# A change to a kernel

A Trainium2 kernel in raw Bass. Each change is traced through the code before it is run; then its result is given, and at the end why.

## The inputs

From the reference program:

~~~python
D_MODEL = 1024
BATCH = 1
SEQ = 1024
DEPTH = 1
CHUNK = 64
BLOCK_Q = 128
N_BRANCH = 4
HEAD_DIM = 64
BRANCH_HEADS = 4
BRANCH_WIDTH = BRANCH_HEADS * HEAD_DIM
LRU_WIDTH = BRANCH_WIDTH
LRU_BLOCKS = BRANCH_HEADS
LRU_BLOCK = LRU_WIDTH // LRU_BLOCKS
LRU_C = 8.0
CONV_W = 4
SB_HEADS = BRANCH_HEADS
SB_WIDTH = BRANCH_WIDTH
GDN_HEADS = BRANCH_HEADS
GDN_WIDTH = BRANCH_WIDTH
RW_HEADS = BRANCH_HEADS
RW_WIDTH = BRANCH_WIDTH
W_LORA = 32
A_LORA = 32
G_LORA = 64
RW_LN_EPS = 64e-5
FFN_DIM = 2816
FFN_CONV_W = 3
EPS = 1e-6
LRU_IN = (LRU_WIDTH, LRU_WIDTH)
SB_IN = (SB_WIDTH, SB_WIDTH, SB_WIDTH)
GDN_IN = (GDN_WIDTH, GDN_WIDTH, GDN_WIDTH, GDN_WIDTH, GDN_HEADS, GDN_HEADS)
RW_IN = (RW_WIDTH, RW_WIDTH, RW_WIDTH, W_LORA, A_LORA, G_LORA)
MIXER_IN = (sum(LRU_IN), sum(SB_IN), sum(GDN_IN), sum(RW_IN))
IN_DIM = sum(MIXER_IN)
kernel_name = "hybrid_gated_parallel_mixer_trunk"
~~~

The reference program's inputs, by name, type and shape:

~~~text
x: float32 [1, 1024, 1024]
c: float32 [1, 1024]
norm1_g: float32 [1, 1024]
norm2_g: float32 [1, 1024]
final_g: float32 [1024]
w_ada: float32 [1, 1024, 6144]
b_ada: float32 [1, 6144]
w_in: float32 [1, 1024, 3208]
lru_conv_w: float32 [1, 4, 256]
lru_conv_b: float32 [1, 256]
lru_w_r: float32 [1, 4, 64, 64]
lru_b_r: float32 [1, 256]
lru_w_i: float32 [1, 4, 64, 64]
lru_b_i: float32 [1, 256]
lru_lambda: float32 [1, 256]
gdn_conv_w: float32 [1, 4, 768]
gdn_a_log: float32 [1, 4]
gdn_dt_bias: float32 [1, 4]
gdn_norm_g: float32 [1, 64]
rw_mu: float32 [1, 896]
rw_w0: float32 [1, 256]
rw_w_up: float32 [1, 32, 256]
rw_a0: float32 [1, 256]
rw_a_up: float32 [1, 32, 256]
rw_g_up: float32 [1, 64, 256]
rw_k_k: float32 [1, 256]
rw_k_a: float32 [1, 256]
rw_r_k: float32 [1, 4, 64]
rw_ln_g: float32 [1, 256]
rw_ln_b: float32 [1, 256]
w_branch: float32 [1, 4, 256, 1024]
w_gate: float32 [1, 4, 1024, 1024]
b_gate: float32 [1, 4, 1024]
w_out: float32 [1, 1024, 1024]
ffn_w_gate: float32 [1, 1024, 2816]
ffn_w_up: float32 [1, 1024, 2816]
ffn_conv_w: float32 [1, 3, 2816]
ffn_w_down: float32 [1, 2816, 1024]
~~~

## The kernel

This version passes the check below. Parts that the changes do not touch are left out, as marked.

~~~python
from contextlib import ExitStack
import numpy as np
import concourse.bass as bass
from concourse import mybir
F32 = mybir.dt.float32
F32R = mybir.dt.float32r
ALU = mybir.AluOpType
ACT = mybir.ActivationFunctionType
P = 128
D = 1024
S = 1024
KT = D // P
# ... lines 13 to 24 left out
U_MIX, U_BR, U_OUT, U_FFN = 26, 58, 62, 70
UNITS = U_FFN + 2 * FT + 4 * NG + 2
OUT_ORDER = [0, 1, 2, "gate", 3, 4, "up", 5, 6, 7]
OUT_POS = {m: U_OUT + p for p, m in enumerate(OUT_ORDER)}
# ... lines 29 to 34 left out
JOBS_AHEAD = 8
PAIRS = len(SB_STEPS) // 2
SIGS = []
for _p in range(PAIRS):
    _base = SIGS[-1] if SIGS else 0
    _two = SB_STEPS[2 * _p][0] >= 4
    SIGS += [_base + (6 if _two else 2), _base + (8 if _two else 4)]
LRU_JOBS = [range(0, 2), range(2, 5), range(5, JOBS_AHEAD)]
RAW_AHEAD = 6
RAW_PER_BLOCK = (3, 3, 3, 3, 3, 3, 4, 4)
JOBS, UNIT, U_KIND = [], {}, []
_q = 0
for _i in range(NB):
    _first = RAW_AHEAD if _i == 0 else _q % 2
    _end = _q + RAW_PER_BLOCK[_i] + (RAW_AHEAD if _i == 0 else 0)
    _jobs = ([("raw", _q + _k) for _k in range(_first)] + [("mix", _k) for _k in range(4)]
             + [("raw", _k) for _k in range(_q + _first, _end)])
    _at = 0
    JOBS.append([])
    for _kind, _k in _jobs:
        _unit = ("raw", _k // 2) if _kind == "raw" else ("mix", _i, _k // 2)
        if _unit not in UNIT:
            UNIT[_unit] = U_MIX + len(U_KIND)
            U_KIND.append(_unit)
        _at += 24 if _kind == "raw" else 30
        JOBS[_i].append((_kind, _k, UNIT[_unit], _at))
    _q = _end
# ... lines 62 to 71 stand in the diff
_INV_T = ["rw_Ym", "gd_Ym", "rw_T", "gd_T", "rw_TT", "gd_TT"]
_SUM = ["rw_s", "gd_s", "rw_Yd", "gd_Yd"]
EVENTS = {
    "products": (["rw_p4", "rw_p6", "rw_p5", "rw_p7", "rw_p8", "rw_p3", "rw_r1", "gd_g3", "gd_g4", "gd_g5", "gd_g6"]
                 + _INV_P * 4 + ["inv_Y", "inv_ZT", "r3"]
                 + ["ws"] + _SUM + ["+rw_p2", "ws", "+gd_g1"] + _SUM + ["+gd_g2", "rw_m1", "gd_m", "rw_m2"]),
    "functions": (["rw_tokVA", "rw_tokBK", "rw_x", "gd_eg", "uw"]
                  + ["+rw_sq", "+rw_ex", "+rw_ex", "+rw_ex", "+rw_dec", "+gd_sq", "+gd_bb", "+rw_ln", "+rw_rn"]
                  + ["+gd_ln", "+gd_rn", "rw_y", "gd_y2", "+gd_dt", "gd_lno", "gd_rno", "rw_y2", "rw_lno", "rw_rno"]),
    "values": (["rw_akt", "rw_akt", "rw_ltr", "rw_ltr", "rw_ltr", "rw_bon", "rw_T", "gd_kb", "gd_tok", "gd_tok", "gd_ltr", "gd_qkt", "gd_T"]
               + _INV_T * 2 + _INV_T[:2] + ["+rw_kkr", "+rw_gs", "+rw_gs"] + _INV_T[2:] + _INV_T
               + ["rw_Ym", "gd_Ym", "+rw_gm", "+rw_k2", "rw_TT", "gd_TT"]
               + ["new_u", "+rw_bonp"] + ["rw_S"] * 4 + ["gd_S"] * 4
               + ["+rw_ar", "+rw_ar", "+rw_km", "new_u", "+rw_bm", "+rw_tl", "+rw_tl"] + ["rw_S"] * 4 + ["gd_S"] * 4
               + ["+gd_kn", "+gd_kq", "+gd_dtm", "rw_yc", "gd_o", "rw_o"]),
}
ORDER = {}
for _group, _labels in EVENTS.items():
    ORDER[_group] = [(_l[1:], 0) for _l in _labels if _l[0] == "+"]
    for _i in range(NB):
        ORDER[_group] += [(_l[1:], _i + 1) if _l[0] == "+" else (_l, _i) for _l in _labels if _l[0] != "+" or _i < NB - 1]
PAR = {}
_n = 0
for _name, _w in (("n1", 8), ("n2", 8), ("nf", 8), ("b_ada", 48), ("lru_cw", 8), ("lru_cb", 2), ("lru_br", 2),
                  ("lru_bi", 2), ("lru_lam", 2), ("gdn_cw", 24), ("rw_mu", 7), ("rw_w0", 2), ("rw_a0", 2),
                  ("rw_kk", 2), ("rw_ka", 2), ("rw_rk", 2), ("rw_lng", 2), ("rw_lnb", 2), ("b_gate", 32),
                  ("ffn_cw", 66), ("gdn_ng", 1), ("alog", 4), ("dtb", 4)):
# ... lines 99 to 106 left out
def mask_table():
# ... lines 108 to 113 left out
    for s in (1, 2, 4, 8, 16, 32):
        t[f"lv{s}"] = (r // (2 * s) == c // (2 * s)) & (r % (2 * s) >= s) & (c % (2 * s) < s)
# ... lines 116 to 121 left out
def program(nc, a, out):
    ctx = ExitStack()
    with ctx:
# ... lines 125 to 129 left out
        def sem(name):
            name = group_of.get(name, name)
            if name not in sems:
                sems[name] = ctx.enter_context(nc.semaphore(name))
            return sems[name]
# ... lines 135 to 177 left out
        gb = [gbank[:, i, :] for i in range(4)]
        mb = [mbank[:, i, :] for i in range(4)]
# ... lines 180 to 199 left out
        rw, gd = {}, {}
        def rooms(table, prefix, *entries):
            for n_, c_ in entries:
                table[n_] = room(prefix + n_, c_)
        pblk = room("pblk", P_EARLY * P)
        rooms(rw, "rw_", *((n_, 256) for n_ in ("gs", "gm", "ex0", "exn", "kkr", "t1", "rn")))
# ... lines 206 to 217 left out
        rooms(gd, "gd_", *((n_, 256) for n_ in ("qd", "eg", "vb", "kbe", "kd", "qkt", "TT", "o", "y2", "rno")))
# ... lines 219 to 240 left out
        def halves(ap, s_, upper):
            return ap.rearrange("p (n w c) -> p w n c", w=2, c=s_)[:, upper]
        vtok = fa[:, 10:12, :].rearrange("p t s -> p (t s)")
        SQ, ACC, RSTD = 16, 18, 19
        G = [flat[:, 8 * S + s_ * (S + 2):8 * S + (s_ + 1) * (S + 2)] for s_ in range(2)]
# ... lines 246 to 251 left out
        def _(sp):
            def unit(name, row, slot, u, cols=KT * P):
                if not (isinstance(u, int) and u < 2):
                    sp.wait_ge(sem("w_split"), u - 1)
                sp.dma_start(w_raw[:, slot, 0:cols], a[name][row]).then_inc(sem(f"w_in{slot}"), 16)
# ... lines 257 to 260 left out
            for k in range(KT):
                sp.dma_start(fa[:, k, :], a["xT"][k]).then_inc(sem(f"x_in{k}"), 16)
                if k < 2:
                    unit("w_in", k, k, k)
# ... lines 265 to 272 left out
            for u in range(2, 4):
                unit("w_in", u, u % 2, u)
# ... lines 275 to 287 left out
            with sp.Fori(0, 3) as i:
                for s in range(2):
                    unit("w_in", i * 2 + (4 + s), s, i * 2 + (4 + s))
# ... lines 291 to 296 left out
            for u in range(10, 26):
                unit("w_in", u, u % 2, u)
            def gate_unit(kind, *which):
                u = UNIT[(kind, *which)]
                if kind == "raw":
                    unit("w_gate", which[0], u % 2, u)
                else:
                    unit("w_mix", 2 * which[0] + which[1], u % 2, u, W_COLS)
# ... lines 305 to 314 left out
            def block_out(i):
                sp.wait_ge(sem("gated"), i * 4 + 4)
# ... lines 317 to 331 left out
                        gate_unit("mix", i + 1, n)
                    block_out(i)
                    gz_in(i + 1)
            def o_in(n):
                sp.dma_start(o_room[n], o_scr[2 * n:2 * n + 2, :, 0:O_COLS].rearrange("t p c -> p t c")).then_inc(sem(f"o_in{n}"), 16)
            sp.wait_ge(sem("block_stored"), 48 * (NB - 1))
            sp.wait_ge(sem("pblk_read"), NB)
            o_in(0)
            sp.wait_ge(sem("rw_p3"), at("rw_p3", NB - 1))
            o_in(1)
            unit("w_branch", 0, 0, U_BR)
            def gate_in(pair, s_):
                sp.dma_start(fa[:, GATE_TILE + s_, :], sig_scr[pair, s_ % 2]).then_inc(sem(f"sig_in{s_}"), 16)
            sp.wait_ge(sem("r3"), at("r3", NB - 1))
            sp.wait_ge(sem("sig_stored"), 64 * (NB - 1))
            for s_ in range(4):
                if s_ == 2:
                    sp.wait_ge(sem("gated"), 4 * NB)
                gate_in(s_ // 2, s_)
            sp.dma_start(fa[:, 4:7, :], mix_scr[4:7].rearrange("t p c -> p t c")).then_inc(sem("mix_in1"), 16)
            sp.wait_ge(sem("o_lo"), 2)
            sp.dma_start(fa[:, 0:4, :], mix_scr[0:4].rearrange("t p c -> p t c")).then_inc(sem("mix_in0"), 16)
            unit("w_branch", 1, 1, U_BR + 1)
            unit("w_branch", 2, 0, U_BR + 2)
            for un in range(1, 4):
                for s_ in range(4):
                    sp.wait_ge(sem("mixed"), 4 * un + s_ - 3)
# ... lines 359 to 368 stand in the diff
            with sp.Fori(0, (UNITS - U_OUT) // 2 - 1) as i:
                for n in range(2):
                    unit("w_tail", i * 2 + (2 + n), n, i * 2 + (U_OUT + 2 + n))
            for n in range(2 * KT):
                hf, k = divmod(n, KT)
                sp.wait_ge(sem("out_done"), n + 1)
                sp.dma_start(out[k][:, hf * HALF:(hf + 1) * HALF], fa[:, k, hf * HALF:(hf + 1) * HALF]).then_inc(sem("stored"), 16)
            sp.wait_ge(sem("stored"), 32 * KT)
        @block.gpsimd
        def _(pool):
            pool.memset(zero[:], 0.0).then_inc(sem("zero_set"), 1)
            pool.memset(eps[:, 0:1], EPS).then_inc(sem("zero_set"), 1)
            pool.memset(eps[:, 1:2], RW_LN_EPS).then_inc(sem("zero_set"), 1)
            pool.memset(lora[:], 0.0).then_inc(sem("zero_set"), 1)
            pool.memset(state[:], 0.0).then_inc(sem("zero_set"), 1)
            pool.wait_ge(sem("zero_set"), 5)
            def split(u, slot, landed, cols=KT * P, used=None, to=None):
                raw = w_raw[:, slot, 0:cols]
                hi, lo = to or (w_hi[:, slot, 0:cols], w_lo[:, slot, 0:cols])
                pool.wait_ge(sem(f"w_in{slot}"), landed)
                if used:
                    pool.wait_ge(*used)
                elif not (isinstance(u, int) and u < 2):
                    pool.wait_ge(sem("gb2_full"), u - 1)
                w = cols // 4
                pieces = [slice(n * w, (n + 1) * w) for n in range(4)]
                for c in pieces:
# ... lines 396 to 424 left out
            for un in range(4):
                to = None if un < 2 else (h_hi[:, 4 + un, :], h_lo[:, 4 + un, :])
                split(U_BR + un, un % 2, 16 * ((U_BR + un) // 2 + 1), used=(sem("gb2_full"), min(U_BR - 1 + un, U_BR)), to=to)
# ... lines 428 to 449 left out
        def _(pe):
# ... lines 451 to 457 left out
            def gemm(bank, slot, hf, rhs_hi, rhs_lo, ks, first=0, last=None, off=0):
                last = 3 * ks if last is None else last
                for q in range(first, last):
# ... lines 461 to 492 left out
            def in_job(j, first=0, last=None):
                u, hf = 10 + j // 2, j % 2
                if first == 0:
                    pe.wait_ge(sem("w_split"), u + 1)
                    pe.wait_ge(sem(f"gb{2 * hf}_read"), u)
                mm = gemm(2 * hf, u % 2, hf, h_hi, h_lo, KT, first, last)
# ... lines 499 to 560 left out
            def gates(i, upto):
                while at_mm[i] < upto:
                    kind, k, u, end = next(job for job in JOBS[i] if job[3] > at_mm[i])
# ... lines 564 to 575 left out
                    else:
                        if q == 24 and i * 4 + k == 0:
                            for nm, c_ in (("lru_hi", 2), ("lru_lo", 2), ("sb_hi", 8), ("sb_lo", 8)):
                                pe.wait_ge(sem(nm), c_)
                        elif q == 24:
                            pe.wait_ge(sem("gated"), i * 4 + k)
# ... lines 582 to 651 left out
            for i in range(NB):
# ... lines 653 to 655 left out
                def heads(bank, lhs, rhs, signal=None, off=0, first=None):
                    for h in range(4):
                        hc = slice(h * 64, h * 64 + 64)
                        for c in chunks:
                            mm = pe.matmul(mb[bank][c, off + h * 64:off + h * 64 + 64], lhs[c, hc],
                                           m_("ident")[c, c] if rhs is None else rhs[c, hc],
                                           start=True if first is None else first and h == 0, stop=True,
                                           skip_group_check=first is not None)
                    if signal:
                        mm.then_inc(done(signal, i), 1)
                def scores(b0, key, both, signal):
                    for h in range(4):
                        r, t = 64 * (h % 2), h // 2
                        for c in chunks:
                            out_ = mb[b0 + h % 2][c, 0:256].rearrange("p (w t n) -> p w t n", w=2, t=2)[:, :, t, :]
                            rhs = both[r:r + 64, t * 256:(t + 1) * 256].rearrange("p (w n) -> p w n", w=2)[:, :, c]
                            last = pe.matmul(out_, key[r:r + 64, t * P + c.start:t * P + c.stop], rhs, start=True, stop=True)
# ... lines 673 to 738 left out
                def inv_product(bank, lhs, rhs, h, src, dst, s_=None, upper=0):
                    hc = slice(h * 64, h * 64 + 64)
                    o_, r_ = bank[dst, hc], rhs[src, hc]
                    if s_:
                        o_, r_ = halves(o_, s_, upper), halves(r_, s_, upper)
                    return pe.matmul(o_, lhs[src, hc], r_, start=True, stop=True)
                for lv in range(5):
                    size = 2 << lv
                    wide = None if lv == 0 else size
                    pe.wait_ge(sem("gd_T"), at("gd_T", i, lv + 1))
# ... lines 749 to 754 left out
                    gates(i, FILL_INV[lv])
                    pe.wait_ge(sem("gd_Ym"), at("gd_Ym", i, lv + 1))
                    if lv:
                        pe.wait_ge(sem("gd_TT"), at("gd_TT", i, lv))
                    if lv < 4:
# ... lines 760 to 765 left out
                    for h in range(4):
                        for n_, b_ in enumerate((rw, gd)):
                            bank = mb[2][:, 256 * n_:256 * n_ + 256]
# ... lines 769 to 772 left out
                def u_bank(e, par_):
                    return mb[2 if e == par_ else 1]
                for nm, off, b_, rhs, key in (("rw", 0, rw, rw["x"], rw["tokVA"][:, 256:512]), ("gd", 256, gd, gd["vb"], gd["kbe"])):
                    pe.wait_ge(sem("gd_TT"), at("gd_TT", i, 5))
                    for h in range(4):
                        u_ = 256 + off // 2 + h // 2 * 64
                        for c in chunks:
                            pe.matmul(u_bank(h % 2, c.start // 64)[c, u_:u_ + 64], b_["TT"][c, h * 64:h * 64 + 64], rhs[c, h * 64:h * 64 + 64],
                                      start=nm == "rw" and h < 2, stop=True, skip_group_check=True)
                    for h in range(4):
                        r, o_ = 64 * (h % 2), off // 2 + h // 2 * 64
                        for c, bank in zip(chunks, (0, 3)):
                            last = pe.matmul(mb[bank][r:r + 64, o_:o_ + 64], key[c, h * 64:h * 64 + 64],
                                             b_["TT"][c, h * 64:h * 64 + 64], start=True, stop=True)
                last.then_inc(done("r3", i), 1)
                gates(i, FILL_STATE[0])
                def from_state(par_):
                    R = slice(64 * par_, 64 * par_ + 64)
                    if par_:
                        pe.wait_ge(sem("gd_S"), at("gd_S", i, 4))
                    elif i:
                        pe.wait_ge(sem("gd_S"), at("gd_S", i - 1))
                    else:
                        pe.wait_ge(sem("zero_set"), 5)
                    if par_ == 0:
                        pe.wait_ge(sem("uw"), at("uw", i))
                    if par_:
                        pe.wait_ge(sem("gd_Yd"), at("gd_Yd", i, 1))
                    for nm, st, yb in (("gd", 1, 3), ("rw", 0, 2)):
                        for t in range(2):
                            y_ = slice(t * P + 64 * par_, t * P + 64 * par_ + 64)
                            for r in (0, 64):
                                q_ = ar_i[r:r + 64, t * 256 + P + 64 * par_:t * 256 + P + 64 * par_ + 64] if nm == "rw" else gd["qd"][r:r + 64, y_]
                                pe.matmul(mb[yb][r:r + 64, y_], state[r:r + 64, st, t, r:r + 64], q_,
                                          start=nm == "gd" and par_ == 0 and t == 0, stop=True, skip_group_check=True)
                    for st in range(2):
                        for t in range(2):
                            w_, u_ = par_ * 256 + st * P + t * 64, 256 + st * P + t * 64
                            for e, r in enumerate((0, 64)):
                                last = pe.matmul(u_bank(e, par_)[R, u_:u_ + 64], uw[r:r + 64, w_:w_ + 64], state[r:r + 64, st, t, r:r + 64],
                                                 start=False, stop=True, skip_group_check=True)
                    last.then_inc(done("ws", i), 1)
                def to_state(par_):
# ... lines 816 to 830 stand in the diff
                            for lhs, rhs in terms:
                                for r in (0, 64):
                                    hc, c = slice(t * P + r, t * P + r + 64), t * P + 64 * par_
                                    last = pe.matmul(mb[yb][r:r + 64, c:c + 64], lhs[R, hc], rhs[R, hc], start=False, stop=True,
                                                     skip_group_check=True)
                        last.then_inc(done(f"{nm}_Yd", i), 1)
                from_state(0)
                gates(i, FILL_STATE[1])
                to_state(0)
                if i < NB - 1:
                    key_norm(i + 1)
                gates(i, FILL_STATE[2])
                from_state(1)
                if i < NB - 1:
                    gd_norm(i + 1)
                gates(i, FILL_STATE[3])
                to_state(1)
                if i < NB - 1:
                    gd_sums(i + 1)
                gates(i, FILL_STATE[4])
                pe.wait_ge(sem("rw_y"), at("rw_y", i))
                pe.wait_ge(sem("gd_S"), at("gd_S", i, 8))
                pe.matmul(mb[0][:, 0:256], m_("bd"), rw["y"], start=True, stop=True).then_inc(done("rw_m1", i), 1)
                pe.wait_ge(sem("gd_y2"), at("gd_y2", i))
                pe.matmul(mb[1][:, 0:256], m_("bd"), gd["y2"], start=True, stop=True).then_inc(done("gd_m", i), 1)
                gates(i, FILL_STATE[5])
                pe.wait_ge(sem("rw_y2"), at("rw_y2", i))
                pe.matmul(mb[0][:, 256:512], m_("bd"), rw["y2"], start=True, stop=True).then_inc(done("rw_m2", i), 1)
                gates(i, FILL_STATE[6])
            pe.wait_ge(sem("gated"), 4 * NB)
            for hf in range(2):
                pe.wait_ge(sem(f"gb{2 * hf}_read"), U_BR)
            def branch_product(t):
                m, br = divmod(t, 2)
                un, c = m // 2, m % 2 * 512 + br * 256
                hi, lo = (w_hi[:, un, :], w_lo[:, un, :]) if un < 2 else (h_hi[:, 4 + un, :], h_lo[:, 4 + un, :])
                if t % 4 == 0:
                    pe.wait_ge(sem("w_split"), U_BR + 1 + un)
                if t < 2:
                    pe.wait_ge(sem("o_lo"), 3 + br)
                else:
                    pe.wait_ge(sem("gated"), 4 * NB + t - 1)
                for hf in range(2):
                    for k in range(2):
                        for which in range(3):
                            w = (lo if which == 2 else hi)[:, c + k * P:c + (k + 1) * P]
                            r = ra[:, 4 * br + (2 if which == 1 else 0) + k, hf * HALF:(hf + 1) * HALF]
                            mm = pe.matmul(gb[2 * br + hf], w, r, start=(k == 0 and which == 0), stop=(k == 1 and which == 2))
                mm.then_inc(sem("br_full"), 1)
            def first_out_tile(k):
                if k == 0:
                    pe.wait_ge(sem("w_split"), OUT_POS[0] + 1)
                    pe.wait_ge(sem("rw_rno"), at("rw_rno", NB - 1))
                    pe.wait_ge(sem("rw_o"), at("rw_o", NB - 1))
                pe.wait_ge(sem("mixed_lo"), k + 1)
                for hf in range(2):
                    for which in range(3):
                        w = (w_lo if which == 2 else w_hi)[:, 0, k * P:(k + 1) * P]
                        r = (h_lo if which == 1 else h_hi)[:, k, hf * HALF:(hf + 1) * HALF]
                        mm = pe.matmul(mb[hf], w, r, start=(k == 0 and which == 0), stop=(k == KT - 1 and which == 2))
                    if k == KT - 1:
# ... lines 892 to 900 stand in the diff
                for hf in range(2):
                    if m == 1:
                        pe.wait_ge(sem("gated"), 6 * NB)
                    else:
                        pe.wait_ge(sem("x1"), m * 2 + hf - 3)
                    gemm(2 * hf + slot, slot, hf, h_hi, h_lo, KT).then_inc(sem("half_done"), 1)
            for m in range(1, KT - 1):
                out_unit(m, m % 2)
            def sum_over_channels(hf):
                pe.wait_ge(sem("sq_added"), KT - 1 + hf)
                pe.matmul(mb[hf], m_("ones"), fa[:, ACC, hf * HALF:(hf + 1) * HALF], start=True,
                          stop=True).then_inc(sem("sq_summed"), 1)
            pe.wait_ge(sem("w_split"), OUT_POS[KT - 1] + 1)
            for hf in range(2):
                pe.wait_ge(sem("x1"), 2 * (KT - 1) + hf - 3)
                gemm(2 * hf + 1, 1, hf, h_hi, h_lo, KT, 0, 12)
                if hf == 1:
                    sum_over_channels(0)
                gemm(2 * hf + 1, 1, hf, h_hi, h_lo, KT, 12, 24).then_inc(sem("half_done"), 1)
            def ffn_tile(t, u):
                for up in range(2):
                    pe.wait_ge(sem("w_split"), u + (1 + up))
                    for hf in range(2):
                        pe.wait_ge(sem("up_read" if up else "gate_read"), t * 2 + (hf - 1))
                        gemm(2 * hf + up, up, hf, h_hi, h_lo, KT).then_inc(sem("half_done"), 1)
            def first_tile():
                for hf in range(2):
                    pe.wait_ge(sem("x1"), 2 * KT - 1 + hf)
                    for k in range(KT):
# ... lines 930 to 932 left out
                        for up, s_ in enumerate(FIRST_SLOT.values()):
                            for which in range(3):
                                w = ra[:, s_ + (4 if which == 2 else 0), k * P:(k + 1) * P]
# ... lines 936 to 998 left out
        def _(act):
# ... lines 1000 to 1010 left out
            act.preload_act_table_set("natural_log_exp_and_others")
# ... lines 1012 to 1039 left out
            def in_read(j):
# ... lines 1041 to 1044 left out
                elif u < 19:
# ... lines 1046 to 1184 left out
            act.preload_act_table_set("natural_log_exp_and_others")
# ... lines 1186 to 1229 left out
            for i in range(NB):
                ahead = i < NB - 1
                late = LATE_MIX[i]
                f_state = FILL_OF[i][3]
                mixes = [n for n, job in enumerate(JOBS[i]) if job[0] == "mix"]
                raws = [(job[1], job[3]) for job in JOBS[i][mixes[-1] + 1:]]
                def raw_gates(lo, hi):
                    for q, end in raws:
                        if lo < end <= hi:
                            gate_raw(q)
                def gate_sig(job):
                    n, hf = divmod(job, 2)
                    act.wait_ge(sem(f"gb{2 * hf}_full"), UNIT[("mix", i, n)] + 1)
                    if i * 4 + job:
                        act.wait_ge(sem("gated"), i * 4 + job)
                    act.activation(sig, gb[2 * hf], ACT.Sigmoid, bias=pc("b_gate", 8 * n + i)).then_inc(sem(f"gb{2 * hf}_read"), 1)
                def last_o_hi(n, made, o_):
                    act.wait_ge(sem(made), at(made, NB - 1))
                    act.activation(ra[:, 4 * n:4 * n + 2, O_COLS:], t2(o_), ACT.Copy).then_inc(sem("o_hi"), 1)
                act.wait_ge(sem("rw_p4"), at("rw_p4", i))
                act.activation(rw["tokVA"], mb[3], ACT.Copy).then_inc(done("rw_tokVA", i), 1)
                act.wait_ge(sem("rw_p5"), at("rw_p5", i))
                act.activation(rw["tokBK"], mb[2], ACT.Copy).then_inc(done("rw_tokBK", i), 1)
                if i == 0:
                    gate_raw(4)
                act.wait_ge(sem("rw_r1"), at("rw_r1", i))
                act.activation(rw["x"], mb[3][:, 0:256], ACT.Copy).then_inc(done("rw_x", i), 1)
                act.wait_ge(sem("gd_g3"), at("gd_g3", i))
                act.activation(gd["eg"], gb[3][:, 0:256], ACT.Exp).then_inc(done("gd_eg", i), 1)
# ... lines 1259 to 1273 stand in the diff
                else:
                    act.wait_ge(sem("gb1_full"), 4 * NB)
                    for n in range(2):
                        act.wait_ge(sem(f"o_in{n}"), 16)
                        act.activation(ra[:, 4 * n:4 * n + 2, 0:O_COLS], o_room[n], ACT.Copy).then_inc(sem("o_hi"), 1)
                raw_gates(0, f_state[2])
                if ahead:
                    prep_gd_root(i + 1)
                raw_gates(f_state[2], f_state[4])
                act.wait_ge(sem("rw_Yd"), at("rw_Yd", i, 2))
                act.activation(rw["y"], mb[2][:, 0:256], ACT.Copy).then_inc(done("rw_y", i), 1)
                act.wait_ge(sem("gd_Yd"), at("gd_Yd", i, 2))
                act.activation(gd["y2"], mb[3][:, 0:256], ACT.Square).then_inc(done("gd_y2", i), 1)
                if ahead:
                    prep_gd_decay(i + 1)
                act.wait_ge(sem("gd_m"), at("gd_m", i))
                act.activation(gd["rno"], mb[1][:, 0:256], ACT.Ln, bias=eps[:, 0:1], scale=1.0 / HEAD).then_inc(done("gd_lno", i), 1)
                act.wait_ge(sem("gd_lno"), at("gd_lno", i))
                act.activation(gd["rno"], gd["rno"], ACT.Exp, scale=-0.5).then_inc(done("gd_rno", i), 1)
                act.wait_ge(sem("rw_yc"), at("rw_yc", i))
                act.activation(rw["y2"], rw["yc"], ACT.Square).then_inc(done("rw_y2", i), 1)
                raw_gates(f_state[4], f_state[5])
                if not ahead:
                    last_o_hi(0, "gd_o", gd["o"])
                act.wait_ge(sem("rw_m2"), at("rw_m2", i))
                act.activation(rw["u"], mb[0][:, 256:512], ACT.Ln, bias=eps[:, 1:2], scale=1.0 / HEAD).then_inc(done("rw_lno", i), 1)
                act.wait_ge(sem("rw_lno"), at("rw_lno", i))
# ... lines 1301 to 1304 left out
            act.preload_act_table_set("sigmoid_and_others")
# ... lines 1306 to 1334 left out
            act.preload_act_table_set("natural_log_exp_and_others")
# ... lines 1336 to 1350 left out
            def ffn_act(t, s_, half):
                for hf in range(2):
                    act.wait_ge(sem("half_done"), half + (2 * hf if isinstance(t, int) and t == 0 else hf))
                    act.activation(G[s_][:, 2 + hf * HALF:2 + (hf + 1) * HALF], gb[2 * hf], ACT.Copy).then_inc(sem("gate_read"), 1)
                act.wait_ge(sem("conv"), t + 1)
                act.activation(C[s_], C[s_], ACT.Gelu_apprx_tanh).then_inc(sem("gelu"), 1)
            def ffn_hi(t, s_, j):
                act.wait_ge(sem("up_read"), t * 2 + 2)
                act.activation(ra[:, j, :], fa[:, 13 + s_, :], ACT.Copy).then_inc(sem("act_hi"), 1)
# ... lines 1360 to 1370 left out
            ffn_act(FT - 1, 1, 2 * (UNITS - U_OUT) - 7)
            ffn_hi(FT - 1, 1, 1)
            act.preload_act_table_set("natural_log_exp_and_others")
# ... lines 1374 to 1391 left out
        def _(dve):
# ... lines 1393 to 1647 left out
            for i in range(NB):
                ahead = i < NB - 1
                def gated(job):
                    n, hf = divmod(job, 2)
                    dve.wait_ge(sem(f"gb{2 * hf}_read"), UNIT[("mix", i, n)] + 1)
                    dve.wait_ge(sem("gb1_full"), i * 4 + job + 1)
                    m_half = mix[:, hf * HALF:(hf + 1) * HALF]
                    if n == 0:
                        if hf == 0 and i:
                            dve.wait_ge(sem("block_stored"), 48 * i)
                        dve.tensor_tensor(m_half, sig, gb[1], ALU.mult).then_inc(sem("gated"), 1)
                    else:
                        k = did(dve.tensor_tensor(sig, sig, gb[1], ALU.mult))
                        after(k)
                        dve.tensor_tensor(m_half, m_half, sig, ALU.add).then_inc(sem("gated"), 1)
                def first_blocks(nm, b_, turned, signal, add):
                    T, TT = b_["T"], b_["TT"]
                    if nm == "gd":
                        did(dve.tensor_tensor(t64(TT), t64(b_["ltr"]), over4("lv1T"), ALU.mult))
                    dve.wait_ge(sem(signal), at(signal, i))
                    if nm == "rw":
# ... lines 1669 to 1672 left out
                    k2 = did(dve.tensor_tensor(t64(TT), over4("ident"), t64(TT), ALU.add if nm == "rw" else ALU.subtract))
                    after(k2)
                    dve.tensor_tensor(t64(T), over4("ident"), t64(T), add).then_inc(done(f"{nm}_T", i), 1)
                dve.wait_ge(sem("rw_p6"), at("rw_p6", i))
                dve.tensor_tensor(eo(rw["akt"]), both(0)[:, :, 0], eo_mask("strict"), ALU.mult).then_inc(done("rw_akt", i), 1)
                dve.tensor_tensor(eo(rw["rkt"]), both(0)[:, :, 1], eo_mask("tri"), ALU.mult).then_inc(done("rw_akt", i), 1)
                dve.wait_ge(sem("rw_p7"), at("rw_p7", i))
                dve.tensor_tensor(eo(rw["ltr"]), mbank[:, 2:4, 256:384].rearrange("p b (t c) -> p b t c", t=2), eo_mask("nstrict"),
                                  ALU.mult).then_inc(done("rw_ltr", i), 1)
                dve.tensor_tensor(eo(rw["TT"]), both(2)[:, :, 0], eo_mask("lv1T"), ALU.mult).then_inc(done("rw_ltr", i), 1)
                dve.tensor_tensor(eo(rw["rbt"]), both(2)[:, :, 1], eo_mask("tri"), ALU.mult).then_inc(done("rw_ltr", i), 1)
                dve.wait_ge(sem("rw_p3"), at("rw_p3", i))
                dve.tensor_tensor(rw["bon"], gb[3][:, 0:256], v_, ALU.mult).then_inc(done("rw_bon", i), 1)
                dve.wait_ge(sem("rw_ltr"), at("rw_ltr", i, 2))
                first_blocks("rw", rw, mbank[:, 0:2, 0:P].rearrange("p b (t c) -> p b t c", t=2), "rw_p8", ALU.add)
                dve.wait_ge(sem("gd_g3"), at("gd_g3", i))
                dve.wait_ge(sem("gd_eg"), at("gd_eg", i))
                dve.tensor_tensor(kbq[:, :, 0, :], t2(gd["kn"]), t2(gb[3][:, 256:512]), ALU.mult).then_inc(done("gd_kb", i), 1)
                did(dve.tensor_tensor(t2(gd["qd"]), kbq[:, :, 1, :], t2(gd["eg"]), ALU.mult))
                dve.wait_ge(sem("gd_g4"), at("gd_g4", i))
                dve.tensor_tensor(h64(gd["vb"]), h64(mb[1][:, 256:512]), per_head(i, 1, 64), ALU.mult).then_inc(done("gd_tok", i), 1)
                dve.tensor_tensor(h64(gd["kbe"]), h64(mb[1][:, 0:256]), per_head(i, 4, 64), ALU.mult).then_inc(done("gd_tok", i), 1)
                dve.tensor_tensor(h64(gd["kd"]), h64(mb[1][:, 0:256]), per_head(i, 3, 64), ALU.mult).then_inc(sem("pblk_read"), 1)
                dve.wait_ge(sem("gd_g5"), at("gd_g5", i))
                dve.wait_ge(sem("gd_dt"), at("gd_dt", i))
                k = did(dve.tensor_tensor(eo(gd["ltr"]), both(2)[:, :, 0], eo(gd["dt"]), ALU.mult))
                after(k)
                dve.tensor_tensor(t64(gd["ltr"]), t64(gd["ltr"]), over4("strict"), ALU.mult).then_inc(done("gd_ltr", i), 1)
# ... lines 1701 to 1715 stand in the diff
                        prep_key_scale(i + 1)
                    if lv < 4:
                        dve.wait_ge(sem("inv_Z"), at("inv_Z", i, lv + 1))
                        for nm, b_, bank in (("rw", rw, mb[1]), ("gd", gd, gb[3])):
                            T = halves(b_["T"], size, 0)
                            dve.tensor_tensor(T, T, halves(bank[:, 0:256], size, 0), ALU.subtract).then_inc(done(f"{nm}_T", i), 1)
                    dve.wait_ge(sem("inv_ZT"), at("inv_ZT", i, lv + 1))
                    for nm, b_, off in (("rw", rw, 0), ("gd", gd, 256)):
                        TT = halves(b_["TT"], size, 1)
                        dve.tensor_tensor(TT, TT, halves(mb[2][:, off:off + 256], size, 1), ALU.subtract).then_inc(done(f"{nm}_TT", i), 1)
                def new_values(par_):
                    R = slice(64 * par_, 64 * par_ + 64)
                    dve.wait_ge(sem("ws"), at("ws", i, par_ + 1))
# ... lines 1729 to 1735 stand in the diff
                                e_ = t * P + 64 * par_ + 63
                                decay = rw_dec[r:r + 64, i % 2, 2 * t + par_:2 * t + par_ + 1] if nm == "rw" else gd["eg"][r:r + 64, e_:e_ + 1]
                                dve.scalar_tensor_tensor(state[r:r + 64, st_, t, r:r + 64], state[r:r + 64, st_, t, r:r + 64],
                                                         decay, s_bank[r:r + 64, t * P + r:t * P + r + 64], ALU.mult,
                                                         ALU.add).then_inc(done(f"{nm}_S", i), 1)
                def o_lo(n, nth, cols, o_):
# ... lines 1742 to 1751 stand in the diff
                    o_lo(0, 1, slice(0, O_COLS), o_room[0])
                dve.wait_ge(sem("rw_dec"), at("rw_dec", i))
                next_state(0)
                if ahead:
                    prep_decayed(i + 1)
# ... lines 1757 to 1762 stand in the diff
                if ahead:
                    prep_gd(i + 1)
                dve.wait_ge(sem("rw_m1"), at("rw_m1", i))
                dve.scalar_tensor_tensor(rw["yc"], mb[0][:, 0:256], -1.0 / HEAD, rw["y"], ALU.mult, ALU.add).then_inc(done("rw_yc", i), 1)
                dve.wait_ge(sem("gd_rno"), at("gd_rno", i))
                k = did(dve.scalar_tensor_tensor(gd["o"], mb[3][:, 0:256], pc("gdn_ng"), gd["rno"], ALU.mult, ALU.mult))
                after(k)
                dve.wait_ge(sem("gz_in"), i * 16 + 16)
                dve.tensor_tensor(gd["o"], gd["o"], gd["z"], ALU.mult).then_inc(done("gd_o", i), 1)
                if not ahead:
                    o_lo(0, 3, slice(O_COLS, S), t2(gd["o"]))
                dve.wait_ge(sem("rw_rno"), at("rw_rno", i))
                k = did(dve.tensor_tensor(rw["yc"], rw["yc"], rw["u"], ALU.mult))
                after(k)
                for t in range(2):
                    c = slice(t * P, (t + 1) * P)
                    k = did(dve.tensor_scalar(rw["yc"][:, c], rw["yc"][:, c], pc("rw_lng", t), pc("rw_lnb", t), ALU.mult, ALU.add))
                after(k)
                k = did(dve.tensor_tensor(rw["yc"], rw["yc"], rw["bon"], ALU.add))
                after(k)
                dve.tensor_tensor(rw["o"], rw["yc"], rw["gate"], ALU.mult).then_inc(done("rw_o", i), 1)
                if not ahead:
                    dve.wait_ge(sem("rw_o"), at("rw_o", i))
                    o_lo(1, 4, slice(O_COLS, S), t2(rw["o"]))
            def mixed_lo(k):
                dve.wait_ge(sem("mixed_hi"), k + 1)
                dve.tensor_tensor(h_lo[:, k, :], fa[:, k, :], h_hi[:, k, :].bitcast(F32), ALU.subtract).then_inc(sem("mixed_lo"), 1)
            for m in range(KT):
                for n in range(2):
                    t, s_ = 2 * m + n, (2 * m + n) % 4
                    dve.wait_ge(sem("gate_set"), t + 1)
                    dve.wait_ge(sem("br_full"), t + 1)
                    dve.tensor_tensor(fa[:, GATE_TILE + s_, :], fa[:, GATE_TILE + s_, :],
                                      gbank[:, 2 * n:2 * n + 2, :].rearrange("p b s -> p (b s)"), ALU.mult).then_inc(sem("gated"), 1)
                    if m < KT - 1:
                        dve.wait_ge(sem(f"mix_in{m // 4}"), 16)
                    dve.wait_ge(sem("gated"), 4 * NB + t + 1)
                    if n:
                        dve.wait_ge(sem("mixed"), t)
                    dve.tensor_tensor(fa[:, m, :], fa[:, m, :], fa[:, GATE_TILE + s_, :], ALU.add).then_inc(sem("mixed"), 1)
# ... lines 1803 to 1821 left out
            for s_ in range(2):
                dve.tensor_copy(G[s_][:, 0:2], zero[:, 0:2]).then_inc(sem("g_halo"), 1)
# ... lines 1824 to 1854 left out
            def ffn_dve(t, s_, up_half, cw):
                dve.wait_ge(sem("gate_read"), t * 2 + 2)
                dve.tensor_scalar(C[s_], G[s_][:, 2:2 + S], cw[2], None, ALU.mult).then_inc(sem("conv_steps"), 1)
                dve.wait_ge(sem("conv_steps"), t * 2 + 1)
                dve.scalar_tensor_tensor(C[s_], G[s_][:, 1:1 + S], cw[1], C[s_], ALU.mult, ALU.add).then_inc(sem("conv_steps"), 1)
                dve.wait_ge(sem("conv_steps"), t * 2 + 2)
                dve.scalar_tensor_tensor(C[s_], G[s_][:, 0:S], cw[0], C[s_], ALU.mult, ALU.add).then_inc(sem("conv"), 1)
                dve.wait_ge(sem("gelu"), t + 1)
                for hf in range(2):
                    c = slice(hf * HALF, (hf + 1) * HALF)
                    dve.wait_ge(sem("half_done"), up_half + (2 * hf - 2 if isinstance(t, int) and t == 0 else hf - 1))
                    dve.tensor_tensor(fa[:, 13 + s_, c], C[s_][:, c], gb[2 * hf + 1], ALU.mult).then_inc(sem("up_read"), 1)
            def ffn_lo(t, s_, j):
                dve.wait_ge(sem("act_hi"), t + 1)
                dve.tensor_tensor(ra[:, GT + j, :], fa[:, 13 + s_, :], ra[:, j, :].bitcast(F32), ALU.subtract).then_inc(sem("act_lo"), 1)
# ... lines 1870 to 1888 left out
            ffn_dve(FT - 1, 1, 2 * (UNITS - U_OUT) - 4, taps(FT - 1))
# ... lines 1890 to 1912 left out
def host_layout(x):
# ... lines 1914 to 1923 left out
    lru, sbw, gdn, rw = w[:, :512], w[:, 512:1280], w[:, 1280:2312], w[:, 2312:]
# ... lines 1925 to 1927 left out
    wg, wb = x["w_gate"][0], x["w_branch"][0]
# ... lines 1929 to 1931 left out
    t["w_branch"] = f(np.stack([tiles(wb[n]) for n in (2, 3)], axis=1).reshape(4, 4, P, 2 * P).transpose(0, 2, 1, 3)
# ... lines 1933 to 1945 left out
    t["w_tail"] = f(np.stack(units))
# ... lines 1947 to 1972 left out
~~~

## The check

Each version is built for the chip and then run in the instruction-level simulator with its race detector on. The run must end, and the outputs must be finite and agree with the reference within bounds. A version can fail by a data race, a semaphore race, a deadlock, NaN or inf, wrong values, a read of memory that it has not written, or a refusal by the build. The simulator fills memory that was never written with NaN and refuses most reads of bytes that still belong to an earlier tile.

## Change 1, to the kernel above

~~~diff
--- before.py
+++ after.py
@@ -62,10 +62,10 @@
 assert _q == 4 * NB and U_MIX + len(U_KIND) == U_BR
 LATE_MIX = [JOBS[_i][0][0] == "raw" for _i in range(NB)]
 FILL_TAIL, FILL_PRE = (6, 12, 18, 24), (48, 64, 76, 92, 110)
-FILL = {False: ((10, 22, 34, 39, 46), (58, 70, 82, 94, 104), 110, (118, 126, 136, 150, 164, 178, 192)),
-        True: ((10, 22, 36, 41, 50), (64, 78, 92, 106, 118), 128, (140, 148, 156, 166, 176, 184, 192)),
-        "first": ((120, 134, 150, 156, 164), (178, 192, 206, 220, 234), 246, (260, 270, 282, 294, 306, 320, 336)),
-        "full": ((10, 22, 38, 43, 50), (64, 78, 92, 106, 116), 122, (130, 140, 152, 168, 184, 200, 216))}
+FILL = {False: ((10, 22, 36, 41, 48), (58, 68, 78, 88, 96), 104, (114, 120, 130, 140, 156, 174, 192)),
+        True: ((12, 26, 42, 50, 58), (72, 86, 100, 113, 123), 130, (138, 144, 154, 162, 172, 182, 192)),
+        "first": ((120, 134, 150, 158, 166), (180, 194, 208, 222, 236), 248, (258, 264, 274, 284, 300, 318, 336)),
+        "full": ((10, 22, 38, 43, 50), (64, 78, 92, 104, 113), 121, (130, 138, 150, 164, 180, 198, 216))}
 FILL_OF = [FILL["first" if _i == 0 else "full" if RAW_PER_BLOCK[_i] == 4 else LATE_MIX[_i]] for _i in range(NB)]
 E_HALF = float(np.exp(-0.5))
 _INV_P = ["inv_Y", "inv_Z", "inv_ZT"]
@@ -359,10 +359,10 @@
                     if un == 3 and s_ == 2:
                         sp.wait_ge(sem("sig_stored"), 64 * NB)
                     gate_in(2 * un + s_ // 2, s_)
-                if un == 1:
-                    unit("w_branch", 3, 1, U_BR + 3)
-                else:
-                    unit("w_tail", un - 2, un % 2, U_OUT + un - 2)
+                    if un == 1 and s_ == 0:
+                        unit("w_branch", 3, 1, U_BR + 3)
+                    elif (un, s_) in ((1, 3), (2, 2)):
+                        unit("w_tail", un - 1, (un - 1) % 2, U_OUT + un - 1)
             for k in range(KT):
                 sp.wait_ge(sem("mixed_lo"), k + 1)
                 sp.dma_start(fa[:, k, :], a["xT"][k]).then_inc(sem(f"x_in{k}"), 16)
@@ -816,15 +816,14 @@
                     R = slice(64 * par_, 64 * par_ + 64)
                     pe.wait_ge(sem("new_u"), at("new_u", i, par_ + 1))
                     for nm, terms, s_bank in (("rw", ((rw["tokBK"][R, 0:256], rw["u"]), (rw["tokBK"][R, 256:512], rw["tokVA"])), mb[0]),
-                                              ("gd", ((gd["kd"][R, :], gd["u"]),), gb[1])):
-                        if nm == "gd" and par_ == 0:
-                            pe.wait_ge(sem("gated"), i * 4 + 4)
+                                              ("gd", ((gd["kd"][R, :], gd["u"]),), mb[1])):
                         for t in range(2):
                             for n_, (key, val) in enumerate(terms):
                                 for r in (0, 64):
                                     hc = slice(t * P + r, t * P + r + 64)
-                                    last = pe.matmul(s_bank[r:r + 64, hc], key[:, hc], val[R, hc], start=n_ == 0,
-                                                     stop=n_ == len(terms) - 1)
+                                    last = pe.matmul(s_bank[r:r + 64, hc], key[:, hc], val[R, hc],
+                                                     start=n_ == 0 and (nm == "rw" or par_ == 1), stop=n_ == len(terms) - 1,
+                                                     skip_group_check=nm == "gd")
                         last.then_inc(done(f"{nm}_s", i), 1)
                     for nm, terms, yb in (("rw", ((rw["u"], rw["rbt"]), (rw["tokVA"], rw["rkt"])), 2), ("gd", ((gd["u"], gd["qkt"]),), 3)):
                         for t in range(2):
@@ -892,9 +891,9 @@
                         mm.then_inc(sem("half_done"), 1)
             for t in range(2 * KT):
                 branch_product(t)
-                if t >= 11 and t % 2:
-                    first_out_tile(t // 2 - 5)
-            for k in range(3, KT):
+                if t >= 10:
+                    first_out_tile(t - 10)
+            for k in range(6, KT):
                 first_out_tile(k)
             def out_unit(m, slot):
                 pe.wait_ge(sem("w_split"), OUT_POS[m] + 1)
@@ -1259,15 +1258,12 @@
                 act.preload_act_table_set("sigmoid_and_others")
                 if late:
                     gate_raw(JOBS[i][mixes[0] - 1][1])
-                for job in range(3 if late else 4):
+                for job in range(3):
                     gate_sig(job)
-                if not late:
-                    act.preload_act_table_set("natural_log_exp_and_others")
                 act.wait_ge(sem("r3"), at("r3", i))
                 act.activation(uw.rearrange("p (c n) -> p c n", c=2), mbank[:, 0::3, 0:256], ACT.Copy).then_inc(done("uw", i), 1)
-                if late:
-                    gate_sig(3)
-                    act.preload_act_table_set("natural_log_exp_and_others")
+                gate_sig(3)
+                act.preload_act_table_set("natural_log_exp_and_others")
                 if ahead:
                     prep_decay(i + 1)
                     prep_norms(i + 1)
@@ -1701,15 +1697,17 @@
                 dve.tensor_tensor(eo(gd["qkt"]), both(2)[:, :, 1], eo(gd["dt"]), ALU.mult).then_inc(done("gd_qkt", i), 1)
                 dve.wait_ge(sem("gd_qkt"), at("gd_qkt", i))
                 first_blocks("gd", gd, t64(mb[1][:, 0:256]), "gd_g6", ALU.subtract)
-                if not LATE_MIX[i]:
+                if i:
                     gated(0)
                 for lv in range(5):
                     size = 2 << lv
                     dve.wait_ge(sem("inv_Y"), at("inv_Y", i, lv + 1))
                     for nm, b_, bank in (("rw", rw, 0), ("gd", gd, 3)):
                         dve.tensor_tensor(t64(b_["Y"]), t64(mb[bank][:, 0:256]), over4(f"lv{size}"), ALU.mult).then_inc(done(f"{nm}_Ym", i), 1)
-                    if lv == 1 or lv == 3:
-                        gated((lv + 1) // 2 - LATE_MIX[i])
+                    if i == 0 and (lv == 1 or lv == 3):
+                        gated(lv // 2)
+                    if i and lv == 1 + LATE_MIX[i]:
+                        gated(1)
                     if lv == 2 and ahead:
                         prep_keys(i + 1)
                     if lv == 4 and ahead:
@@ -1729,7 +1727,7 @@
                     dve.tensor_copy(u_all[R, :].rearrange("p (q e c) -> p e q c", e=2, c=64),
                                     (mbank[R, 1:3, 256:512] if par_ else mbank[R, 2:0:-1, 256:512]).rearrange("p e (q c) -> p e q c", c=64)).then_inc(done("new_u", i), 1)
                 def next_state(par_):
-                    for nm, st_, s_bank in (("rw", 0, mb[0]), ("gd", 1, gb[1])):
+                    for nm, st_, s_bank in (("rw", 0, mb[0]), ("gd", 1, mb[1])):
                         dve.wait_ge(sem(f"{nm}_s"), at(f"{nm}_s", i, par_ + 1))
                         for t in range(2):
                             for r in (0, 64):
@@ -1742,10 +1740,8 @@
                     dve.wait_ge(sem("o_hi"), nth)
                     dve.tensor_tensor(ra[:, 4 * n + 2:4 * n + 4, cols], o_, ra[:, 4 * n:4 * n + 2, cols].bitcast(F32),
                                       ALU.subtract).then_inc(sem("o_lo"), 1)
-                gated(2 if LATE_MIX[i] else 3)
+                gated(2)
                 new_values(0)
-                if LATE_MIX[i]:
-                    gated(3)
                 if ahead:
                     prep_bonus(i + 1)
                 else:
@@ -1757,6 +1753,7 @@
                 else:
                     o_lo(1, 2, slice(0, O_COLS), o_room[1])
                 new_values(1)
+                gated(3)
                 if ahead:
                     prep_tails(i + 1)
                 next_state(1)
~~~

### Trace

1. The diff, hunk by hunk.
 - FILL: new matmul counts at which gate products are interleaved.
 - SP tail: `unit("w_branch", 3…)`, `w_tail` 0 and 1 are issued earlier; touches w_raw slots 0/1, `w_in*`.
 - to_state: the gd state product moves from gb[1] to mb[1] columns 0:256, start only for par_ 1, and the `gated` wait goes.
 - PE tail: first_out_tile(t-10) from t = 10, leaving k = 6, 7 for the end.
 - ACT: gate_sig(3) always comes after `uw`.
 - DVE: gated(0..3) are moved; next_state reads mb[1]; gated(3) follows new_values(1).

2. Do the has_written bits support `start=False` in mb[1] at par_ 0? In r3, `start=nm == "rw" and h < 2`. h=0, c=64..127: u_bank(0,1) is mb[1], partitions 64-127. h=1, c=0..63: u_bank(1,0) is mb[1], partitions 0-63. All four quadrants of mb[1] are cleared by these starts. The Trainium skill's PSUM page says that a start clears the bits of the whole 2 KiB bank on the written quadrants, and that a matmul without it overwrites where a bit is clear. Later r3 and from_state(0) writes to mb[1] touch only columns from 256 up. So the par_ 0 products overwrite columns 0:256 rather than adding to old inv_Z data. Each region gets one term per par_, so nothing should accumulate.

3. Does this disturb the u values of par_ 1 held in mb[1] partitions 64-127, columns 256:512? At par_ 0 there is no start, so their bits stay set, and from_state(1) with `start=False` still adds. A start there would have cleared them, which explains the condition. At par_ 1 the start clears bits after `wait_ge(sem("new_u"), … par_ + 1)`, when DVE has already copied u. The t/r regions are disjoint and each is a single overwriting term, so cleared bits lose nothing.

4. Reuse and bank conflicts on mb[1]. Is the last inv_Z reader finished? r3 waits gd_TT 5, later in DVE's signalled order than those reads. PE's next printed mb[1] write after gd_s(0) is from_state(1), behind `gd_S … 4`, so DVE's four reads are complete. After gd_s(1), the write `mb[1][:, 0:256]` for gd_m stands behind `gd_S … 8`. The banks of key_norm, gd_norm and gd_sums stand in lines left out. A start by key_norm in mb[1] would also have destroyed the par_ 1 u bits in the earlier version; for gd_norm and gd_sums no printed line decides.

5. New operands: PE writes PSUM, fp32; DVE scalar_tensor_tensor has one PSUM tensor input (s_bank) and SBUF state. Legal, same shape as before.

6. Gate schedule, not late (i=2,4). Mix jobs cover 0-30, 30-60, 60-90, 90-120; the gb[1] part begins at 54, 84, 114 and waits `gated` i*4+1, 2, 3. PE counts are 48 before inversion, then 58, 68, 78, 88, 96, 104, 114, 120. At lv0 PE passes 54: gated(0) precedes DVE's loop and needs 30. At lv1 DVE does gated(1), needing 60; PE reaches 68 before waiting gd_Ym. At lv3 PE passes 84 with gated(1) done. Gated(2) needs 90, reached at lv4 (96). PE passes 114 in FILL_STATE[1], after from_state(0); gated(2) comes before new_values(0). Closed.

7. Late (i=1,3,5). One raw job of 24 first: mix ends at 54, 84, 114, 144; waits at 78, 108, 138. Gated(0) needs 54, the fill is 58. Gated(1) at lv2 needs 84; lv1 ends at 86. The 108 wait falls in lv3 (113), gated(1) done. The 138 wait falls in FILL_STATE[1] (144). Block 0: mix ends 174, 204, 234, 264; gated(0) at lv1 (PE 180 at lv0), gated(1) at lv3 (PE 222), waits 198, 228, 258 fall at lv2, lv4 and FILL_STATE[1]. Closed.

8. Full (i=6,7): counts 50, then 64, 78, 92, 104, 113, then 121. The wait at 114 falls in the fill of 121, and gated(2) now comes after DVE's inversion loop. Does that fill precede the last inv_ZT signal, which DVE must see first? FILL_INV[4] = 113 already covers the stretch before it; the call with 121 is in lines left out. If it stands after inv_ZT, DVE subtracts TT, does gated(2) and PE continues. If before, there is a cycle. The count's place between the FILL_INV and FILL_STATE counts suggests the former, but no printed line proves it.

9. ACT order. gate_sig(2) needs gated 2, which is gated(1), inside the loop. Then r3 and `uw`, which PE needs for from_state(0). gate_sig(3) waits gb2_full (gate part at 138 late, 114 otherwise, both issued by FILL_STATE[1]) and gated 3. DVE's gated(2) depends on neither uw nor ws. Gated(3) after new_values(1) needs gb1_full i*4+4, issued by FILL_STATE[1], and ACT's gate_sig(3), which waits on nothing later. No cycle. The removed `gated` wait on PE protected gb[1], which the state no longer uses; mix jobs of block i+1 keep their own wait. Whether hidden helper code leaned on that wait is not visible.

10. Raw jobs. Full: ends 144, 168, 192, 216 against f_state 150, 180, 198, 216; the third, from 168, needs the read of the first, done by `raw_gates(0, f_state[2])`. Not late: 144, 168, 192 against 130, 156, 174: raw_gates(130,156) takes 144 before the Yd wait, while PE needs it from 168 in FILL_STATE[5]. No cycle.

11. SP. Order of units is unchanged. U_BR+3 = 61 waits w_split 60, and units 58, 59 split with gb2_full at most 58. U_OUT waits 61, after mixed 4; U_OUT+1 waits 62, after mixed 7. Mixed 4 covers t = 0..3, the last users of w_hi slot 0. Mixed 7 does not cover t = 7, the last user of slot 1, so the Pool's own wait must protect w_hi. The default wait `gb2_full` at u-1 = 61 could not be met, because branch products signal br_full, so some `used` argument is needed; its line is left out. The DMA itself writes only w_raw, after its previous split. Closed for the DMA.

12. PE tail. At t=10, k=0 needs w_split 63: U_OUT is issued after mixed 4, well before. h_hi[:, 6] and [:, 7] hold weights for t 8..11 and 12..15; k = 6, 7 run only after t = 15. At t=14, k=4 waits mixed_lo 5 before product 15 is issued. DVE has then finished m=6 and cannot finish m=7. So mixed_lo(4) must be called by the end of m=6, a lag of at most two tiles. The calls of mixed_lo and mixed_hi are left out. With a lag of one or two: t=12 needs k=2 after m=5, t=13 needs k=3 after m=6, both met. A larger lag would deadlock at t=14. The data at k=4 exists from t=9, so nothing inherent prevents it.

13. Last block. gated(3) now follows o_lo(0,1) and o_lo(1,2), which need o_in0 and o_in1. SP issues both before `wait_ge(sem("gated"), 4 * NB)`, so no cycle. ACT's writes of ra wait `gb1_full` 4*NB, issued in FILL_STATE before that.

14. Weighing. No printed line gives a certain fault. Remaining risks are a deadlock through the lag of mixed_lo at t=14 or the place of the 121 fill, then a conflict of gd_norm's hidden bank. The riskiest new access is the non-starting gd state product in mb[1], closed by `start=nm == "rw" and h < 2` clearing both halves and by the `gd_S` waits. The forecast is a pass.

Verdict before the run: it passes the check (chance of passing: 77 in 100).

### Result

The version passed the check. It also gave the right result on a Trainium2 chip.

## Why change 1 passed

A near version deadlocked:

~~~text
DeadlockException: Deadlock detected!
simulate(): machine quiescent with 12 timeline(s) still parked — deadlock:
  Core 0: PE waits for DVE, DVE waits for PE.
  The program has branches, so an instruction said to be still to come may never run.
  Core 0: PE is stuck at I-7657 (Matmult, kernel.py:464): gated (Sem140) is 26 and must be >= 27. DVE I-13630 (TensorTensor, kernel.py:1658) would add 1, but comes 4 instructions after I-13624, where DVE is stuck; 21 more instructions would add to it.
[cut]
~~~

From that version to this one:

~~~diff
--- before.py
+++ after.py
@@ -66,5 +66,5 @@
         True: ((12, 26, 42, 50, 58), (72, 86, 100, 113, 123), 130, (138, 144, 154, 162, 172, 182, 192)),
         "first": ((120, 134, 150, 158, 166), (180, 194, 208, 222, 236), 248, (258, 264, 274, 284, 300, 318, 336)),
-        "full": ((10, 22, 38, 43, 50), (64, 78, 92, 106, 116), 122, (130, 138, 150, 164, 180, 198, 216))}
+        "full": ((10, 22, 38, 43, 50), (64, 78, 92, 104, 113), 121, (130, 138, 150, 164, 180, 198, 216))}
 FILL_OF = [FILL["first" if _i == 0 else "full" if RAW_PER_BLOCK[_i] == 4 else LATE_MIX[_i]] for _i in range(NB)]
 E_HALF = float(np.exp(-0.5))
~~~

The tightest place is the `"full"` schedule of blocks 6 and 7. Mix jobs cover matmuls 0-30, 30-60, 60-90 and 90-120. At `q == 24` the fourth runs `pe.wait_ge(sem("gated"), i * 4 + k)` before matmul 114. That wait needs `gated(2)`, which this change moves from `lv == 3` to after DVE's inversion loop. DVE cannot leave that loop before `dve.wait_ge(sem("inv_ZT"), at("inv_ZT", i, lv + 1))` is met by PE's last level.

`while at_mm[i] < upto` with `FILL_INV[4]` = 113 stops after matmul 112, so PE reaches the level's products without the wait. The near version had 116 and ran into matmul 114. Its message fits block 6: `gated` is 26 and must be >= 27, which is 6 * 4 + 3. PE waits for DVE's `gated(2)` (I-13630), 4 instructions behind I-13624, where DVE waits for PE, likely for the last `inv_ZT`.

The kernel before had 116 too, but `gated(2)` ran at `lv == 3`. The rule comes from code and message: matmul 114 may not be issued before the last `inv_ZT`. The fill of 121 does issue it; its call is in left-out lines. The new `start=False` product in `mb[1]` rests on the has_written rule of the Trainium skill's PSUM page and on r3's clearing starts.

The trace in hindsight. The forecast was right. Step 8 decided it: it set the wait at 114 against 113 and 121 and named the exact cycle, but guessed where the 121 call stands. The completed run settles that it closes no cycle. Step 9 says "gate part at 138 late, 114 otherwise"; block 0 fits neither figure: its jobs begin with raw ones, so `LATE_MIX[0]` is true, and its gate part ends at 258. Step 13 says gb1_full 4*NB is "issued in FILL_STATE"; in block 7 job 3 ends at 120, already inside the separate fill of 121. Steps 4, 11 and 12 rested on left-out lines. The pass settles that the lag of `mixed_lo` does not deadlock at t = 14; how the Pool guards slot 1 of `w_hi` and which banks `gd_norm` uses remain unseen.

To carry over. When a change moves a consumer's step out of a loop that needs the producer, recount for every schedule which fill first issues the matmul waiting on that step. It must come after the producer's last signal into that loop.
